# A change to a kernel

A Trainium2 kernel in Tile for eight cores. Each change is traced through the code before it is run; then its result is given, and at the end why.

## The inputs

From the reference program:

~~~python
D_MODEL = 2048
BATCH = 1
SEQ = 512
DEPTH = 1
CTX_LEN = 256
GRID_W = 64
N_MIXERS = 2
N_HEADS = 16
HEAD_DIM = D_MODEL // N_HEADS
WIN_ROWS = 8
WIN_COLS = 16
Q_COLS = 16
K_COLS = Q_COLS + WIN_COLS
POOL_WINDOWS = (2, 4, 8, 16)
N_POOL_GROUPS = len(POOL_WINDOWS)
POOL_GROUP = D_MODEL // N_POOL_GROUPS
D_FF = -(-8 * D_MODEL // (3 * 256)) * 256
N_ADA = 6
LN_EPS = 1e-5
DN_ALPHA = (2 * DEPTH) ** 0.25
DN_BETA = (8 * DEPTH) ** -0.25
N_NA_LAYERS = len([i for i in range(DEPTH) if i % N_MIXERS == 0])
N_POOL_LAYERS = DEPTH - N_NA_LAYERS
kernel_name = "hybrid_natten_pool_deepnorm_dit"
_drawn_inputs = setup_float32
def setup_float32(seed: int = 0) -> dict:
    key = jax.random.key(0)
    ks = jax.random.split(key, 20)
    f32 = jnp.float32
    def nrm(k, shape, s):
        return jax.random.normal(k, shape, f32) * s
    v_scale = jnp.concatenate([jnp.ones((2 * D_MODEL,), f32), jnp.full((D_MODEL,), DN_BETA, f32)])
    return {
        "x": nrm(ks[0], (BATCH, SEQ, D_MODEL), 1.0),
        "c": nrm(ks[1], (BATCH, D_MODEL), 1.0),
        "ctx": nrm(ks[2], (BATCH, CTX_LEN, D_MODEL), 1.0),
        "c_ctx": nrm(ks[3], (D_MODEL,), 1.0),
        "ada_w": nrm(ks[4], (DEPTH, D_MODEL, N_ADA * D_MODEL), 0.5 * D_MODEL ** -0.5),
        "ada_b": nrm(ks[5], (DEPTH, N_ADA * D_MODEL), 0.02),
        "ln_mix_g": 1.0 + nrm(ks[6], (DEPTH, D_MODEL), 0.02),
        "ln_mix_b": nrm(ks[7], (DEPTH, D_MODEL), 0.02),
        "ln_ffn_g": 1.0 + nrm(ks[8], (DEPTH, D_MODEL), 0.02),
        "ln_ffn_b": nrm(ks[9], (DEPTH, D_MODEL), 0.02),
        "na_w_qkv": nrm(ks[10], (N_NA_LAYERS, D_MODEL, 3 * D_MODEL), D_MODEL ** -0.5) * v_scale,
        "na_w_o": nrm(ks[11], (N_NA_LAYERS, D_MODEL, D_MODEL), DN_BETA * D_MODEL ** -0.5),
        "na_rpb": nrm(ks[12], (N_NA_LAYERS, N_HEADS, 2 * WIN_ROWS - 1, 2 * WIN_COLS - 1), 0.1),
        "pool_w": nrm(ks[13], (N_POOL_LAYERS, N_POOL_GROUPS, POOL_GROUP, POOL_GROUP), DN_BETA * POOL_GROUP ** -0.5),
        "pool_scale": 1.0 + nrm(ks[14], (N_POOL_LAYERS, D_MODEL), 0.05),
        "ffn_w_in": nrm(ks[15], (DEPTH, D_MODEL, 2 * D_FF), D_MODEL ** -0.5),
        "ffn_w_out": nrm(ks[16], (DEPTH, D_FF, D_MODEL), DN_BETA * D_FF ** -0.5),
    }
def setup_float32(seed=0):
    import zlib
    import numpy as np
    out = dict(_drawn_inputs(seed))
    spreads = {}
    factors = {'ctx': 7.255,
     'c_ctx': 3.069,
     'ada_b': 6.55,
     'ln_mix_g': 2.779,
     'ln_mix_b': 2.808,
     'ln_ffn_g': 23.764,
     'ln_ffn_b': 22.959,
     'na_rpb': 200.0}
    for name, (base, spread) in spreads.items():
        noise = np.random.default_rng([zlib.crc32(name.encode()), seed]).standard_normal(out[name].shape)
        drawn = base * np.exp(spread * noise) if base else spread * noise
        out[name] = __import__('jax').numpy.asarray(drawn.astype(out[name].dtype))
    for name, factor in factors.items():
        out[name] = (out[name] * factor).astype(out[name].dtype)
    return out
def setup_inputs():
    return {k: jnp.asarray(v).astype(jnp.bfloat16) for k, v in setup_float32(0).items()}
~~~

## The kernel

This version passes the check below.

~~~python
from contextlib import ExitStack
import concourse.bass as bass
from concourse import mybir
AXES = ("core_a", "core_b", "hbm")
GROUPS = [list(range(8))]
BF = mybir.dt.bfloat16
F32 = mybir.dt.float32
ACTF = mybir.ActivationFunctionType
ALU = mybir.AluOpType
ENG = mybir.EngineType
AX = mybir.AxisListType
ALPHA = 2.0 ** 0.25
EPS = 1e-5
NEG = -1e30
D = 2048
KT = 16
FF = 704
NWARM = 6
def input_shard_spec():
    return {
        "na_rpb": (None, AXES, None, None),
        "na_w_o": (None, None, AXES),
        "ffn_w_out": (None, AXES, None),
    }
def kernel(tc, ins, outs):
    nc = tc.nc
    out = outs[0]
    with ExitStack() as st:
        pp = st.enter_context(tc.sbuf_pool(name="persist", bufs=1))
        ps = st.enter_context(tc.psum_pool(name="psum", bufs=1))
        dp = st.enter_context(tc.tile_pool(name="dram", bufs=1, space=bass.MemoryType.DRAM))
        est = ExitStack()
        ep = est.enter_context(tc.sbuf_pool(name="early", bufs=1))
        def bank(shape, dt=F32, name="bk"):
            return ps.tile(shape, dt, tag="b", bufs=6, name=name)
        def abank(shape, dt=F32, name="ab"):
            return ps.tile(shape, dt, tag="a", bufs=2, name=name)
        st.enter_context(tc.manual_schedule(engines={ENG.PE, ENG.SP, ENG.Activation, ENG.DVE}))
        pid = nc.sync.partition_id()
        trig = []
        def xchg(dst, src, stream, **kw):
            with tc.collective(replica_groups=GROUPS, shared_outs=[dst], sems=1, stream=stream) as cc_:
                (recv,) = cc_.sems
                inc = cc_.remote_dma_broadcast_einops(dst, src, remote_sem=recv, **kw)
                trig.append(cc_.last_trigger)
                cc_.wait_inc(recv, inc, acquire=[dst])
        identf = pp.tile([128, 128], F32, name="identf")
        onesf = pp.tile([128, 128], F32, name="onesf")
        ident = pp.tile([128, 128], BF, name="ident")
        anti = pp.tile([128, 128], BF, name="anti")
        rep16 = pp.tile([16, 128], BF, name="rep16")
        sel8 = pp.tile([8, 128], BF, name="sel8")
        blkq = pp.tile([128, 128], F32, name="blkq")
        nblkq = pp.tile([128, 128], F32, name="nblkq")
        epsr = pp.tile([128, 128], F32, name="epsr")
        onef = pp.tile([128, 1], F32, name="onef")
        ones_row = pp.tile([1, 128], BF, name="ones_row")
        neghalf = pp.tile([128, 4], F32, name="neghalf")
        pad = pp.tile([16, 2, 64], BF, name="pad")
        mk16 = pp.tile([16, 3, 32], BF, name="mk16")
        c_sb = pp.tile([128, 2, 16], BF, name="c_sb")
        nc.scalar.dma_start(out=c_sb[:, 0, :], in_=ins["c"][0].rearrange("(p t) -> p t", t=16))
        nc.scalar.dma_start(out=c_sb[:, 1, :], in_=ins["c_ctx"].rearrange("(p t) -> p t", t=16))
        nc.gpsimd.memset(pad[:], 0.0)
        nc.gpsimd.memset(ones_row[:], 1.0)
        nc.gpsimd.memset(onesf[:], 1.0)
        nc.gpsimd.affine_select(out=ident[:], in_=onesf[:], pattern=[[1, 128]], compare_op=ALU.is_equal,
                                fill=0.0, base=0, channel_multiplier=-1)
        nc.gpsimd.affine_select(out=anti[:], in_=onesf[:], pattern=[[1, 128]], compare_op=ALU.is_equal,
                                fill=0.0, base=-127, channel_multiplier=1)
        nc.gpsimd.affine_select(out=rep16[:], in_=onesf[0:16, :], pattern=[[0, 8], [1, 16]], compare_op=ALU.is_equal,
                                fill=0.0, base=0, channel_multiplier=-1)
        nc.gpsimd.affine_select(out=sel8[:], in_=onesf[0:8, :], pattern=[[0, 16], [1, 8]], compare_op=ALU.is_equal,
                                fill=0.0, base=0, channel_multiplier=-1)
        nc.gpsimd.affine_select(out=identf[:], in_=onesf[:], pattern=[[1, 128]], compare_op=ALU.is_equal,
                                fill=0.0, base=0, channel_multiplier=-1)
        nc.gpsimd.memset(blkq[:], 1.0 / D)
        nc.gpsimd.affine_select(out=blkq[:], in_=blkq[:], pattern=[[-8, 16], [0, 8]], compare_op=ALU.is_ge,
                                fill=0.0, base=0, channel_multiplier=1)
        nc.gpsimd.affine_select(out=blkq[:], in_=blkq[:], pattern=[[8, 16], [0, 8]], compare_op=ALU.is_ge,
                                fill=0.0, base=7, channel_multiplier=-1)
        nc.gpsimd.memset(neghalf[:], -0.5)
        nc.gpsimd.memset(epsr[:], EPS / 128)
        nc.gpsimd.memset(onef[:], 1.0)
        nc.gpsimd.tensor_scalar(nblkq[:], blkq[:], -1.0, None, ALU.mult)
        nc.gpsimd.memset(mk16[:], 0.0)
        for s, j in ((0, 0), (1, 1), (2, 3)):
            m = mk16[:, s, :]
            if j == 1:
                nc.gpsimd.affine_select(out=m, in_=m, pattern=[[1, 32]], compare_op=ALU.is_ge, fill=NEG,
                                        base=-15, channel_multiplier=1)
                nc.gpsimd.affine_select(out=m, in_=m, pattern=[[-1, 32]], compare_op=ALU.is_ge, fill=NEG,
                                        base=30, channel_multiplier=-1)
            elif j == 0:
                nc.gpsimd.affine_select(out=m, in_=m, pattern=[[1, 32]], compare_op=ALU.is_ge, fill=NEG,
                                        base=-7, channel_multiplier=1)
                nc.gpsimd.affine_select(out=m[:, 16:32], in_=m[:, 16:32], pattern=[[-1, 16]], compare_op=ALU.is_ge,
                                        fill=NEG, base=22 - 16, channel_multiplier=-1)
            else:
                nc.gpsimd.affine_select(out=m[:, 0:16], in_=m[:, 0:16], pattern=[[1, 16]], compare_op=ALU.is_ge,
                                        fill=NEG, base=-23, channel_multiplier=1)
                nc.gpsimd.affine_select(out=m, in_=m, pattern=[[-1, 32]], compare_op=ALU.is_ge, fill=NEG,
                                        base=38, channel_multiplier=-1)
        nc.scalar.dma_start(out=pad[0:15, :, 16:47], in_=ins["na_rpb"][0].rearrange("h d x -> d h x"))
        adaw = ins["ada_w"][0].rearrange("(p t) (s c) -> p t s c", t=16, s=6)
        adab = ins["ada_b"].rearrange("o (s c) -> o s c", s=6)
        cols = bass.ds(pid * 256, 256)
        ada1 = []
        def load_ada1(i):
            for s in range(2):
                t = ep.tile([128, 4, 256], BF, tag="ada", bufs=12, name="ada1")
                if i < 3:
                    nc.sync.dma_start(out=t[:], in_=adaw[:, 4 * i:4 * i + 4, s, cols])
                ada1.append(t)
            if i == 3:
                for u in range(2):
                    for s in range(2):
                        nc.sync.dma_start(out=ada1[6 + s][:, 2 * u:2 * u + 2],
                                          in_=adaw[:, 12 + 2 * u:14 + 2 * u, s, cols])
        xs = ep.tile([128, 4, 256], BF, name="xs")
        cs = ep.tile([128, 2, 256], BF, name="cs")
        abrow = pp.tile([1, 6, 256], BF, name="abrow")
        load_ada1(0)
        nc.sync.dma_start(out=xs[:], in_=ins["x"][0].rearrange("(t p) d -> p t d", p=128)[:, :, cols])
        load_ada1(1)
        load_ada1(2)
        nc.sync.dma_start(out=abrow[:], in_=adab[:, :, cols])
        load_ada1(3)
        wq_d = ins["na_w_qkv"][0].rearrange("(k p) (s c) -> k p s c", p=128, s=3)
        wqkv = ep.tile([128, KT, 3, 256], BF, name="wqkv")
        KORD = [2 * R + i for i in range(2) for R in range(8)]
        nc.sync.dma_start(out=cs[:], in_=ins["ctx"][0].rearrange("(t p) d -> p t d", p=128)[:, :, cols])
        scr = dp.tile([2, 16, 64], BF, name="scr")
        th = pp.tile([128, 2, 16], F32, name="th")
        nc.scalar.activation(th[:], c_sb[:], ACTF.Tanh, scale=0.5)
        nc.scalar.dma_start(out=scr[:].rearrange("h d x -> d h x"), in_=pad[:])
        wload = [nc.sync.dma_start(out=wqkv[:, kt], in_=wq_d[kt, :, :, cols]) for kt in KORD[:10]]
        bt = pp.tile([128, 2, 512], BF, name="bt")
        sap = scr[:]
        for h in range(2):
            src = bass.AP(sap.tensor, sap.offset + 1024 * h, [[64, 8], [1, 16], [1, 512]])
            nc.sync.dma_start(out=bt[:, h], in_=src)
        lnv = pp.tile([8, 4, 256], BF, name="lnv")
        for i, n in enumerate(("ln_mix_g", "ln_mix_b", "ln_ffn_g", "ln_ffn_b")):
            nc.sync.dma_start(out=lnv[:, i], in_=ins[n][0].rearrange("(q f) -> q f", q=8))
        for kt in KORD[10:]:
            nc.sync.dma_start(out=wqkv[:, kt], in_=wq_d[kt, :, :, cols])
        sc = pp.tile([128, 16, 2], BF, name="sc")
        s1 = pp.tile([128, 2, 16], F32, name="s1")
        nc.vector.scalar_tensor_tensor(s1[:], th[:], 1.0, c_sb[:], ALU.add, ALU.mult)
        nc.vector.tensor_scalar(sc[:].rearrange("p t v -> p v t"), s1[:], 0.5, None, ALU.mult)
        scf = pp.tile([128, 16], F32, name="scf")
        nc.vector.tensor_scalar(scf[:], s1[:, 0], 0.5, None, ALU.mult)
        onesb = pp.tile([128, 128], BF, name="onesb")
        nc.gpsimd.memset(onesb[:], 1.0)
        scr_b = ep.tile([128, 6, 128], BF, name="scr_b")
        nc.vector.tensor_copy(scr_b[:], sc[:, 10:16, 0:1].to_broadcast([128, 6, 128]))
        pm = abank([128, 2, 2, 2], name="pm")
        pts = [bank([128, 768], BF, name=f"pt{i}") for i in range(2)]
        first = True
        for t in range(16):
            for s in range(2):
                for i in range(2):
                    nc.tensor.matmul(pm[:, s, i], ada1[2 * (t // 4) + s][:, t % 4, i * 128:(i + 1) * 128], sc[:, t, :],
                                     start=first, stop=False, skip_group_check=True)
                    first = False
            if t == 7:
                for i in range(2):
                    for q in range(4):
                        nc.tensor.transpose(pts[i][:, q * 128:(q + 1) * 128], xs[:, q, i * 128:(i + 1) * 128],
                                            ident[:])
        for s in range(2):
            for i in range(2):
                nc.tensor.matmul(pm[:, s, i], abrow[:, s, i * 128:(i + 1) * 128], ones_row[:, 0:2],
                                 start=False, stop=True, skip_group_check=True)
        hx = [ep.tile([128, 8, 512], BF, name=f"hx{i}") for i in range(2)]
        hxc = [ep.tile([128, 8, 256], BF, name=f"hxc{i}") for i in range(2)]
        hm = [ep.tile([128, 512], BF, name=f"hm{i}") for i in range(2)]
        hc = [ep.tile([128, 256], BF, name=f"hc{i}") for i in range(2)]
        def x_send(i):
            ho = hm[i][:].rearrange("p (o r c) -> p r o c", o=8, r=8)
            pi = pts[i][:, 0:512].rearrange("p (r o c) -> p r o c", r=8, o=8)
            nc.vector.tensor_copy(ho[:, 0:4], pi[:, 0:4])
            nc.scalar.copy(ho[:, 4:8], pi[:, 4:8])
            xchg(hx[i][:], hm[i][:], "j2" if i else "j0", repeat="R p f -> S p R f")
        x_send(0)
        mods = pp.tile([128, 8], F32, name="mods")
        mod = pp.tile([128, 8, 8], F32, name="mod")
        nc.scalar.copy(mods[:, 0:4], pm[:, 0].rearrange("p i v -> p (i v)"))
        mop = nc.vector.tensor_scalar(mods[:, 4:8], pm[:, 1].rearrange("p i v -> p (i v)"), 1.0, None, ALU.add)
        tc.add_manual_dep(wload[1].ins, mop.ins.name,
                          mybir.DependencyInfo(mybir.DependencyClass.Sync, mybir.DependencyReason.DATA),
                          reason="weights behind the parameter gather")
        xchg(mod[:], mods[:], "j2", repeat="R p f -> S p R f")
        for i in range(2):
            for q in range(2):
                nc.tensor.transpose(pts[i][:, 512 + q * 128:640 + q * 128], cs[:, q, i * 128:(i + 1) * 128], ident[:])
        def warm(n, rhs=None):
            pw = abank([128, 512], name="pw")
            rhs = g2r[:, 0:2].rearrange("p t f -> p (t f)") if rhs is None else rhs
            for _ in range(n):
                nc.tensor.matmul(pw[:], ident[:], rhs, start=True, stop=True)
        warm(NWARM, xs[:, 0:2].rearrange("p t f -> p (t f)"))
        def c_send(i):
            (nc.scalar.copy if i else nc.vector.tensor_copy)(hc[i][:], pts[i][:, 512:768])
            xchg(hxc[i][:], hc[i][:], "j3" if i else "j1", repeat="R p f -> S p R f")
        ada2 = []
        for t in range(16):
            a = ep.tile([128, 4, 256], BF, tag="ada", bufs=12, name="ada2")
            nc.sync.dma_start(out=a[:], in_=adaw[:, t, 2:6, cols])
            ada2.append(a)
        wo = pp.tile([128, KT, 256], BF, name="wo")
        for i in range(8):
            nc.sync.dma_start(out=wo[:, 2 * i:2 * i + 2],
                              in_=ins["na_w_o"][0].rearrange("(k p) c -> p k c", p=128)[:, 2 * i:2 * i + 2])
        xres = pp.tile([128, 4, 256], BF, name="xres")
        nc.sync.dma_start(out=xres[:], in_=ins["x"][0][bass.ds(pid * 64, 64), :].rearrange(
            "(j a) (q f) -> (a q) j f", j=4, q=8))
        win = pp.tile([128, KT, 2 * FF], BF, name="win")
        win_d = ins["ffn_w_in"][0].rearrange("(k p) (s c) -> k p s c", p=128, s=2)
        for u in range(2):
            for kt in range(KT):
                nc.sync.dma_start(out=win[:, kt, 352 * u:352 * u + 352],
                                  in_=win_d[kt, :, 0, bass.ds(pid * FF + 352 * u, 352)])
                nc.sync.dma_start(out=win[:, kt, FF + 64 + 320 * u:FF + 384 + 320 * u],
                                  in_=win_d[kt, :, 1, bass.ds(pid * FF + 320 * u, 320)])
        nc.sync.dma_start(out=win[:, :, FF:FF + 64],
                          in_=win_d.rearrange("k p s c -> p k s c")[:, :, 1, bass.ds(pid * FF + 640, 64)])
        pmk = abank([128, 96], name="pmk")
        nc.tensor.matmul(pmk[:], rep16[:], mk16[:].rearrange("c s k -> c (s k)"), start=True, stop=True)
        mk = pp.tile([128, 3, 32], BF, name="mk")
        nc.vector.tensor_copy(mk[:].rearrange("p s k -> p (s k)"), pmk[:])
        pk = [bank([128, 512], name=f"pk{h}") for h in range(2)]
        pv = [bank([128, 2, 256], name=f"pv{g}") for g in range(2)]
        pkc = pvc = None
        def mods_of(kt, v):
            R, a = kt // 2, 2 * (kt % 2) + v
            return mod[:, R, a:a + 1], mod[:, R, 4 + a:5 + a]
        biast = pp.tile([128, 2, 3, 4, 64], BF, name="biast")
        def bias_tiles(after):
            OFF = (0, -8, -16)
            for h in range(2):
                btv = bt[:, h].rearrange("p (r x) -> p r x", x=64)
                for s in range(3):
                    for (slot, ok, n) in (((0, 0, 4),) if s != 1 else ((0, 3, 1), (1, 0, 3))):
                        x0 = 16 + OFF[s] + 8 * ok
                        for u in range(n):
                            op = nc.gpsimd.tensor_tensor(
                                out=biast[:, h, s, slot + u].rearrange("p (r c) -> p r c", c=8),
                                in0=btv[:, :, x0 + 8 * u:x0 + 8 * u + 8],
                                in1=mk[:, s, 8 * (ok + u):8 * (ok + u) + 8].unsqueeze(1).to_broadcast([128, 8, 8]),
                                op=ALU.add)
                            for a_ in after:
                                tc.add_manual_dep(op.ins, a_.ins.name,
                                                  mybir.DependencyInfo(mybir.DependencyClass.NoSync,
                                                                       mybir.DependencyReason.DATA),
                                                  reason="bias tiles behind the gathers")
        NDV = 10
        acc = ep.tile([128, 1024], F32, name="acc")
        accb = ep.tile([128, 1024], BF, name="accb")
        def ada2_dve(t):
            w = ada2[t][:].rearrange("p s c -> p (s c)")
            if t == 0:
                nc.vector.tensor_scalar(acc[:], w, scf[:, t:t + 1], None, ALU.mult)
            else:
                dst = accb if t == NDV - 1 else acc
                nc.vector.scalar_tensor_tensor(dst[:], w, scf[:, t:t + 1], acc[:], ALU.mult, ALU.add)
        lnb = pp.tile([128, 4, 256], F32, name="lnb")
        lna = pp.tile([128, 2, 256], F32, name="lna")
        def ln_vec():
            for i in range(2):
                pl = abank([128, 512], name="pl")
                nc.tensor.matmul(pl[:], sel8[:], lnv[:, 2 * i:2 * i + 2].rearrange("q s f -> q (s f)"), start=True,
                                 stop=True)
                nc.scalar.copy(lnb[:, 2 * i:2 * i + 2].rearrange("q s f -> q (s f)"), pl[:])
                if i == 0:
                    nc.scalar.mul(lna[:].rearrange("q s f -> q (s f)"), pl[:], ALPHA)
        for n0 in (0, 8):
            if n0:
                for n_ in range(8, 16):
                    hx_k = hx[1][:, n_ - 8]
                    sh_, sc_ = mods_of(KORD[n_], 0)
                    nc.vector.tensor_scalar(hx_k, hx_k, sc_, sh_, ALU.mult, ALU.add)
                for t in range(NDV):
                    ada2_dve(t)
            for n_ in range(n0, n0 + 8):
                kt = KORD[n_]
                s_, e_ = n_ == 0, n_ == KT - 1
                hx_k = hx[kt % 2][:, kt // 2]
                sh_, sc_ = mods_of(kt, 0)
                if n0 == 0:
                    nc.vector.tensor_scalar(hx_k, hx_k, sc_, sh_, ALU.mult, ALU.add)
                for h in range(2):
                    nc.tensor.matmul(pk[h][:], wqkv[:, kt, 1, h * 128:(h + 1) * 128], hx_k, start=s_, stop=e_)
                for g in range(4):
                    nc.tensor.matmul(pv[g // 2][:, g % 2], hx_k[:, g * 128:(g + 1) * 128], wqkv[:, kt, 2],
                                     start=s_ and g % 2 == 0, stop=e_, skip_group_check=True)
                if n_ == 2:
                    c_send(0)
                elif n_ == 3:
                    x_send(1)
                elif n_ == 5:
                    c_send(1)
                    del pts[:]
                    bias_tiles(trig[-2:])
            if n0:
                ln_vec()
            else:
                pkc = bank([128, 2, 256], name="pkc")
                pvc = bank([128, 2, 256], name="pvc")
            for n_ in range(n0, n0 + 8):
                kt = KORD[n_]
                s_, e_ = n_ == 0, n_ == KT - 1
                hc_k = hxc[kt % 2][:, kt // 2]
                sh_, sc_ = mods_of(kt, 1)
                nc.scalar.activation(hc_k, hc_k, ACTF.Identity, scale=sc_, bias=sh_)
                for h in range(2):
                    nc.tensor.matmul(pkc[:, h], wqkv[:, kt, 1, h * 128:(h + 1) * 128], hc_k, start=s_ and h == 0,
                                     stop=e_, skip_group_check=True)
                for g in range(2):
                    nc.tensor.matmul(pvc[:, g], hc_k[:, g * 128:(g + 1) * 128], wqkv[:, kt, 2],
                                     start=s_ and g == 0, stop=e_, skip_group_check=True)
        kT = pp.tile([128, 2, 512], BF, name="kT")
        kcT = pp.tile([128, 2, 256], BF, name="kcT")
        V = pp.tile([128, 4, 256], BF, name="V")
        Vm = pp.tile([128, 2, 256], BF, name="Vm")
        Vc = pp.tile([128, 2, 256], BF, name="Vc")
        nc.scalar.copy(kT[:, 0], pk[0][:])
        nc.scalar.copy(kT[:, 1], pk[1][:])
        nc.scalar.copy(V[:, 0:2], pv[0][:])
        nc.scalar.copy(V[:, 2:4], pv[1][:])
        nc.scalar.copy(kcT[:], pkc[:])
        nc.scalar.copy(Vc[:], pvc[:])
        nc.gpsimd.tensor_copy(Vm[0:64, 0], V[0:64, 2])
        nc.gpsimd.tensor_copy(Vm[64:128, 0], V[64:128, 0])
        nc.gpsimd.tensor_copy(Vm[0:64, 1], V[0:64, 3])
        nc.gpsimd.tensor_copy(Vm[64:128, 1], V[64:128, 1])
        qT = pp.tile([128, 2, 512], BF, name="qT")
        SCL = 128.0 ** -0.5
        pqs = {}
        def q_unit(hf, h, u):
            if u == 0:
                pqs[hf, h] = abank([128, 256], name="pq")
            pq = pqs[hf, h]
            for n_ in range(4 * u, 4 * u + 4):
                kt = KORD[n_]
                nc.tensor.matmul(pq[:], wqkv[:, kt, 0, h * 128:(h + 1) * 128],
                                 hx[kt % 2][:, kt // 2, hf * 256:(hf + 1) * 256], start=n_ == 0, stop=n_ == KT - 1)
            if u == 3:
                for jj in range(2):
                    j = 2 * hf + jj
                    qo = qT[:, h, j * 128:(j + 1) * 128].rearrange("p (r o c) -> p o r c", r=8, o=2)
                    qi = pq[:, jj * 128:(jj + 1) * 128].rearrange("p (o r c) -> p o r c", r=8, o=2)
                    if jj == 0:
                        nc.scalar.mul(qo, qi, SCL)
                    else:
                        nc.vector.tensor_scalar(qo, qi, SCL, None, ALU.mult)
        def q_head(hf, h):
            for u in range(4):
                q_unit(hf, h, u)
        oTs = [pp.tile([128, 2, 128], BF, name=f"oTs{j}") for j in range(4)]
        ST = {}
        def att_s(j, h, post=True):
            s = bank([128, 512], name="sc_ps")
            qv = qT[:, h, j * 128:(j + 1) * 128]
            ko = kT[:, h].rearrange("p (o x) -> p o x", o=8)
            nc.tensor.matmul(s[:, 256:512], qv, kcT[:, h], start=True, stop=True)
            if j in (0, 3):
                o0 = 0 if j == 0 else 4
                nc.tensor.matmul(s[:, 0:256], qv, ko[:, o0:o0 + 4], start=True, stop=False)
            else:
                o0 = 1 if j == 1 else 3
                nc.tensor.matmul(s[:, 0:64], qv, ko[:, o0 + 3], start=True, stop=False)
                nc.tensor.matmul(s[:, 64:256], qv, ko[:, o0:o0 + 3], start=False, stop=False)
            sl = (0, 1, 1, 2)[j]
            nc.tensor.matmul(s[:, 0:256], anti[:], biast[:, h, sl].rearrange("p o x -> p (o x)"), start=False,
                             stop=True)
            ST[j, h] = s
            if post:
                att_p(j, h)
        def att_p(j, h):
            s = ST[j, h]
            nm = pp.tile([128, 1], F32, tag="nm", bufs=4, name="nm")
            nc.vector.tensor_reduce(nm[:], s[:], AX.X, ALU.max, negate=True)
            P = pp.tile([128, 512], BF, tag="P", bufs=4, name="P")
            rs = pp.tile([128, 1], F32, tag="rs", bufs=4, name="rs")
            nc.scalar.activation(P[:], s[:], ACTF.Exp, bias=nm[:], accum_out=rs[:])
            ST[j, h] = (P, rs)
        def att_n(j, h):
            P, rs = ST[j, h]
            ri = pp.tile([128, 1], F32, tag="ri", bufs=4, name="ri")
            nc.vector.reciprocal(ri[:], rs[:])
            nc.vector.tensor_scalar(P[:], P[:], ri[:], None, ALU.mult)
        def att_t(j, h):
            P, rs = ST[j, h]
            pt = bank([128, 512], BF, name="ptp")
            for t in range(4):
                nc.tensor.transpose(pt[:, t * 128:(t + 1) * 128], P[:, t * 128:(t + 1) * 128], ident[:])
            PT = pp.tile([128, 512], BF, tag="PT", bufs=2, name="PT")
            nc.scalar.copy(PT[:], pt[:])
            ST[j, h] = PT
        def att_o(j, h):
            PT = ST.pop((j, h))
            hs = slice(h * 128, (h + 1) * 128)
            tl = [(V[:, 0, hs], V[:, 1, hs]), (Vm[:, 0, hs], V[:, 1, hs]), (Vm[:, 1, hs], V[:, 2, hs]),
                  (V[:, 2, hs], V[:, 3, hs])][j]
            po = bank([128, 128], name="po")
            vs = [tl[0], tl[1], Vc[:, 0, hs], Vc[:, 1, hs]]
            for t in range(4):
                nc.tensor.matmul(po[:], vs[t], PT[:, t * 128:(t + 1) * 128], start=t == 0, stop=t == 3)
            nc.vector.tensor_copy(oTs[j][:, h], po[:])
        psm = [None, None]
        def ada2_unit(t):
            if t == NDV:
                psm[:] = [abank([128, 512], name=f"a2{i}") for i in range(2)]
            for i in range(2):
                nc.tensor.matmul(psm[i][:], scr_b[:, t - NDV], ada2[t][:, 2 * i:2 * i + 2].rearrange("p s c -> p (s c)"),
                                 start=t == NDV, stop=False)
            if t == 15:
                for i in range(2):
                    nc.tensor.matmul(psm[i][:], onesb[:], accb[:, 512 * i:512 * i + 512], start=False, stop=False)
                for i in range(2):
                    nc.tensor.matmul(psm[i][:], ones_row[:],
                                     abrow[:, 2 + 2 * i:4 + 2 * i].rearrange("p s c -> p (s c)"), start=False,
                                     stop=True)
        a2r = pp.tile([128, 2, 256], F32, name="a2r")
        g1r = pp.tile([128, 256], F32, name="g1r")
        g2r = pp.tile([128, 8, 256], BF, name="g2r")
        A2 = pp.tile([128, 256], F32, name="A2")
        B2 = pp.tile([128, 256], F32, name="B2")
        def ada2_send():
            a2s = pp.tile([16, 2, 256], F32, name="a2s")
            g2s = pp.tile([128, 256], BF, name="g2s")
            nc.scalar.copy(g1r[:], psm[0][:, 0:256])
            nc.vector.tensor_copy(a2s[:, 0], psm[0][0:16, 256:512])
            nc.vector.tensor_scalar(a2s[:, 1], psm[1][0:16, 0:256], 1.0, None, ALU.add)
            nc.scalar.copy(g2s[:], psm[1][:, 256:512])
            xchg(a2r[:], a2s[:], "j2", repeat="R a s f -> S (a R) s f")
            xchg(g2r[:], g2s[:], "j3", repeat="R p f -> S p R f")
        def ln_mods():
            nc.vector.tensor_tensor(A2[:], lnb[:, 0], a2r[:, 1], ALU.mult)
            nc.vector.tensor_tensor(B2[:], lnb[:, 1], a2r[:, 1], ALU.mult)
            nc.vector.tensor_tensor(B2[:], B2[:], a2r[:, 0], ALU.add)
        oTr, ysd = {}, {}
        yrec = [pp.tile([128, 2, 256], BF, name=f"yr{i}") for i in range(2)]
        def gather_o(j):
            oTr[j] = pp.tile([128, 8, 256], BF, tag="oTr", bufs=2, name="oTr")
            xchg(oTr[j][:], oTs[j][:].rearrange("p h t -> p (h t)"), f"j{j}", repeat="R p f -> S p R f")
        def wo_j(j):
            py = bank([128, 256], name="py")
            for k in range(KT):
                nc.tensor.matmul(py[:], oTr[j][:, k // 2, (k % 2) * 128:(k % 2 + 1) * 128], wo[:, k], start=k == 0,
                                 stop=k == KT - 1)
            ysd[j] = pp.tile([128, 256], BF, tag="ysd", bufs=2, name="ysd")
            nc.vector.tensor_tensor(ysd[j][:], py[:], g1r[:], ALU.mult)
            xchg(yrec[j // 2][:, j % 2], ysd[j][:], f"j{j}", rearrange="R (S a) f -> S (a R) f")
        A = [(0, 0), (0, 1), (1, 0), (1, 1)]
        B = [(2, 0), (2, 1), (3, 0), (3, 1)]
        q_head(0, 0)
        q_head(0, 1)
        att_s(*A[0])
        ada2_unit(10)
        ada2_unit(11)
        att_s(*A[1])
        att_n(*A[0])
        ada2_unit(12)
        ada2_unit(13)
        att_t(*A[0])
        att_s(*A[2])
        att_n(*A[1])
        ada2_unit(14)
        ada2_unit(15)
        ada2_send()
        att_t(*A[1])
        att_o(*A[0])
        att_s(*A[3])
        att_n(*A[2])
        q_unit(1, 0, 0)
        q_unit(1, 0, 1)
        att_t(*A[2])
        att_o(*A[1])
        gather_o(0)
        att_n(*A[3])
        q_unit(1, 0, 2)
        q_unit(1, 0, 3)
        att_t(*A[3])
        att_o(*A[2])
        q_unit(1, 1, 0)
        att_o(*A[3])
        gather_o(1)
        q_unit(1, 1, 1)
        q_unit(1, 1, 2)
        wo_j(0)
        ln_mods()
        q_unit(1, 1, 3)
        est.close()
        LN = {}
        def ln_in(key, y_ap, nj, res, alpha):
            st0 = pp.tile([128, 1], F32, tag="lns0", bufs=2, name="lns0")
            st1 = pp.tile([128, 1], F32, tag="lns1", bufs=2, name="lns1")
            sq = pp.tile([128, nj, 256], BF, tag=f"lnq{nj}", bufs=1, name="lnq")
            if res is None:
                t = y_ap
            else:
                t = pp.tile([128, nj, 256], F32, tag=f"lnt{nj}", bufs=2, name="lnt")
            for jj in range(nj):
                if res is None:
                    nc.vector.tensor_reduce(st0[:], t[:, jj], AX.X, ALU.add)
                else:
                    nc.vector.scalar_tensor_tensor(t[:, jj], res[:, jj], alpha, y_ap[:, jj], ALU.mult, ALU.add,
                                                   accum_out=st0[:])
                nc.scalar.activation(sq[:, jj], t[:, jj], ACTF.Square, accum_out=st1[:])
            LN[key] = (t, st0, st1)
        def ln_stat(key, nj):
            t, st0, st1 = LN[key]
            pst = abank([128, 3], name="pst")
            nc.tensor.matmul(pst[:, 2:3], epsr[:], onef[:], start=True, stop=False, skip_group_check=True)
            nc.tensor.matmul(pst[:, 0:1], nblkq[:], st0[:], start=False, stop=True, skip_group_check=True)
            nc.tensor.matmul(pst[:, 1:2], blkq[:], st0[:], start=False, stop=True, skip_group_check=True)
            nc.tensor.matmul(pst[:, 2:3], blkq[:], st1[:], start=False, stop=True, skip_group_check=True)
            mv = pp.tile([128, 3], F32, tag="lnm", bufs=2, name="lnm")
            nc.vector.tensor_copy(mv[:], pst[:])
            ve = pp.tile([128, 1], F32, tag="lnve", bufs=2, name="lnve")
            nc.vector.scalar_tensor_tensor(ve[:], mv[:, 0:1], mv[:, 1:2], mv[:, 2:3], ALU.mult, ALU.add)
            rstd = pp.tile([128, 1], F32, tag="lnr", bufs=2, name="lnr")
            nc.gpsimd.tensor_tensor(out=rstd[:], in0=ve[:], in1=neghalf[:, 0:1], op=ALU.pow)
            LN[key] = (t, mv, rstd)
        def ln_out(key, nj, outs_):
            t, mv, rstd = LN[key]
            us = {}
            for n_, (dst, g, b) in enumerate(outs_):
                for jj in range(nj):
                    u = pp.tile([128, 256], F32, tag=f"lnu{n_}", bufs=2, name="lnu")
                    nc.vector.scalar_tensor_tensor(u[:], t[:, jj], mv[:, 0:1], g, ALU.add, ALU.mult)
                    us[jj] = u
                for jj in range(nj):
                    op = nc.vector.scalar_tensor_tensor(dst[:, jj], us[jj][:], rstd[:, jj:jj + 1], b, ALU.mult,
                                                        ALU.add)
            return op
        h2b = {}
        def ln1_a(j):
            hf, jj = j // 2, j % 2
            ln_in(("m", j), yrec[hf][:, jj:jj + 1], 1, xres[:, j:j + 1], ALPHA)
        def ln1_b(j):
            ln_stat(("m", j), 1)
        def ln1_c(j):
            h2b[j] = pp.tile([128, 1, 256], BF, tag="h2b", bufs=2, name="h2b")
            ln_out(("m", j), 1, [(h2b[j], A2[:], B2[:])])
        def ln1_d(j):
            hf, jj = j // 2, j % 2
            pt = abank([128, 2, 128], BF, name="pth")
            for i in range(2):
                nc.tensor.transpose(pt[:, i], h2b[j][:, 0, i * 128:(i + 1) * 128], ident[:])
            hs = pp.tile([128, 2, 8, 16], BF, tag="hs", bufs=2, name="hs")
            nc.scalar.copy(hs[:].rearrange("p i q a -> p i a q"), pt[:].rearrange("p i (a q) -> p i a q", q=8))
            xchg(h2r[hf][:, jj].rearrange("p R i q a -> p R (i q a)"), hs[:].rearrange("p i q a -> p (i q a)"),
                 f"j{j}", repeat="R p f -> S p R f")
        def ln1_e(j):
            hf, jj = j // 2, j % 2
            ln_out(("m", j), 1, [(x1a[hf][:, jj:jj + 1], lna[:, 0], lna[:, 1])])
        ln1_a(0)
        wo_j(1)
        ln1_b(0)
        ln1_c(0)
        ln1_a(1)
        lp = st.enter_context(tc.sbuf_pool(name="late", bufs=1, reuse_waits="tile"))
        wout = lp.tile([128, 6, D], BF, name="wout")
        wout_d = ins["ffn_w_out"][0]
        for m in range(6):
            r0 = m * 128 if m < 5 else FF - 128
            for s in range(4):
                nc.sync.dma_start(out=wout[:, m, s * 512:(s + 1) * 512],
                                  in_=wout_d[r0:r0 + 128, s * 512:(s + 1) * 512])
        x1a = [lp.tile([128, 2, 256], F32, name=f"x1{i}") for i in range(2)]
        h2r = [lp.tile([128, 2, 8, 2, 8, 16], BF, name=f"h2r{i}") for i in range(2)]
        aT = [lp.tile([128, 6, 2, 8, 16], BF, name=f"aT{i}") for i in range(2)]
        for i in range(2):
            nc.vector.memset(aT[i][0:64, 5], 0.0)
        def ffn_in(hf, m):
            pg = bank([128, 2, 256], name="pg")
            sg = lp.tile([128, 256], F32, tag="sg", bufs=2, name="sg")
            def rhs(kt):
                return h2r[hf][:, :, :, kt % 2, kt // 2]
            if m < 5:
                for s in range(2):
                    c0 = (0, FF + 64)[s] + m * 128
                    for kt in range(KT):
                        nc.tensor.matmul(pg[:, s], win[:, kt, c0:c0 + 128], rhs(kt), start=kt == 0, stop=kt == KT - 1)
                nc.scalar.activation(sg[:], pg[:, 0], ACTF.Silu)
                nc.vector.tensor_tensor(aT[hf][:, m].rearrange("p j R a -> p (j R a)"), sg[:], pg[:, 1], ALU.mult)
            else:
                for kt in range(KT):
                    nc.tensor.matmul(pg[:, 0], win[:, kt, 640:768], rhs(kt), start=kt == 0, stop=kt == KT - 1)
                nc.scalar.activation(sg[64:128], pg[0:64, 0], ACTF.Silu)
                nc.vector.tensor_tensor(aT[hf][64:128, m].rearrange("p j R a -> p (j R a)"), sg[64:128],
                                        pg[64:128, 0], ALU.mult)
        y2r, fins = {}, {}
        def ffn_out(j):
            hf, jj = j // 2, j % 2
            y2 = lp.tile([128, 8, 256], BF, tag="y2", bufs=2, name="y2")
            cut = [(0, 512), (512, 512), (1024, 512)] + ([(1536, 256), (1792, 256)] if j == 3 else [(1536, 512)])
            for c0, w in cut:
                po = bank([128, w], name="po2")
                for m in range(6):
                    nc.tensor.matmul(po[:], aT[hf][:, m, jj].rearrange("p R a -> p (R a)"), wout[:, m, c0:c0 + w],
                                     start=m == 0, stop=m == 5)
                nc.vector.tensor_tensor(y2[:].rearrange("p q f -> p (q f)")[:, c0:c0 + w], po[:],
                                        g2r[:].rearrange("p q f -> p (q f)")[:, c0:c0 + w], ALU.mult)
            rc = lp.tile([128, 8, 256], BF, tag="rc", bufs=2, name="rc")
            xchg(rc[:], y2[:], f"j{j}", rearrange="R (S a) q f -> S (a q) R f")
            y2r[j] = rc
        oview = out[0].rearrange("(R j a) (q f) -> j (a q) R f", R=8, j=4, q=8)
        def fin_a(j, on_pe):
            hf, jj = j // 2, j % 2
            if on_pe:
                pr = bank([128, 1, 256], name="pr")
                nc.tensor.matmul(pr[:, 0], identf[:], x1a[hf][:, jj], start=True, stop=False)
                for R in range(8):
                    nc.tensor.matmul(pr[:, 0], ident[:], y2r[j][:, R], start=False, stop=R == 7)
                ln_in(("f", j), pr, 1, None, 1.0)
            else:
                pr = lp.tile([128, 1, 256], F32, tag="prs", bufs=1, name="prs")
                nc.vector.tensor_reduce(pr[:, 0], y2r[j][:].rearrange("p R f -> p f R"), AX.X, ALU.add)
                ln_in(("f", j), pr, 1, x1a[hf][:, jj:jj + 1], 1.0)
        def fin_b(j):
            ln_stat(("f", j), 1)
            ob = lp.tile([128, 1, 256], BF, tag="ob", bufs=2, name="ob")
            obop = ln_out(("f", j), 1, [(ob, lnb[:, 2], lnb[:, 3])])
            fin = lp.tile([128, 8, 256], BF, tag="fin", bufs=2, name="fin")
            xchg(fin[:], ob[:, 0], f"j{j}", repeat="R p f -> S p R f")
            fins[j] = (obop, nc.sync.dma_start(out=oview[j], in_=fin[:]))
        att_s(*B[0], post=False)
        ln1_d(0)
        att_s(*B[1], post=False)
        ln1_b(1)
        att_p(*B[0])
        ln1_c(1)
        att_s(*B[2], post=False)
        ln1_d(1)
        att_p(*B[1])
        att_n(*B[0])
        att_s(*B[3], post=False)
        att_p(*B[2])
        att_n(*B[1])
        att_t(*B[0])
        att_p(*B[3])
        att_n(*B[2])
        ffn_in(0, 0)
        att_t(*B[1])
        att_o(*B[0])
        att_n(*B[3])
        att_t(*B[2])
        att_o(*B[1])
        gather_o(2)
        ffn_in(0, 1)
        att_t(*B[3])
        att_o(*B[2])
        att_o(*B[3])
        gather_o(3)
        ln1_e(0)
        ln1_e(1)
        ffn_in(0, 2)
        wo_j(2)
        wo_j(3)
        ln1_a(2)
        ffn_in(0, 3)
        ln1_b(2)
        ln1_c(2)
        ln1_a(3)
        ffn_in(0, 4)
        ln1_d(2)
        ln1_b(3)
        ln1_c(3)
        ffn_in(0, 5)
        ln1_d(3)
        ln1_e(2)
        ln1_e(3)
        ffn_out(0)
        ffn_out(1)
        ffn_in(1, 0)
        ffn_in(1, 1)
        fin_a(0, False)
        ffn_in(1, 2)
        fin_b(0)
        fin_a(1, False)
        ffn_in(1, 3)
        ffn_in(1, 4)
        fin_b(1)
        ffn_in(1, 5)
        ffn_out(2)
        ffn_out(3)
        fin_a(2, True)
        fin_b(2)
        fin_a(3, True)
        fin_b(3)
        tc.add_manual_dep(fins[2][1].ins, fins[3][0].ins.name,
                          mybir.DependencyInfo(mybir.DependencyClass.Sync, mybir.DependencyReason.DATA),
                          reason="store behind the last gather")
~~~

## The check

Each version is built for the chip and then run in the instruction-level simulator with its race detector on. The run must end, and the outputs must be finite and agree with the reference within bounds. A version can fail by a data race, a semaphore race, a deadlock, NaN or inf, wrong values, a read of memory that it has not written, or a refusal by the build. The simulator fills memory that was never written with NaN and refuses most reads of bytes that still belong to an earlier tile. Tile gives a tile its slot at its first write; tiles of one tag take their slots in the order in which the code first writes them, while other ready work may be reordered; a deadlock over slots is found when the kernel is built.

## Change 1, to the kernel above

~~~diff
--- before.py
+++ after.py
@@ -197,7 +197,7 @@
                 nc.tensor.transpose(pts[i][:, 512 + q * 128:640 + q * 128], cs[:, q, i * 128:(i + 1) * 128], ident[:])
         def warm(n, rhs=None):
             pw = abank([128, 512], name="pw")
-            rhs = g2r[:, 0:2].rearrange("p t f -> p (t f)") if rhs is None else rhs
+            rhs = wo[:, 0:2].rearrange("p t f -> p (t f)") if rhs is None else rhs
             for _ in range(n):
                 nc.tensor.matmul(pw[:], ident[:], rhs, start=True, stop=True)
         warm(NWARM, xs[:, 0:2].rearrange("p t f -> p (t f)"))
@@ -281,6 +281,10 @@
                     hx_k = hx[1][:, n_ - 8]
                     sh_, sc_ = mods_of(KORD[n_], 0)
                     nc.vector.tensor_scalar(hx_k, hx_k, sc_, sh_, ALU.mult, ALU.add)
+                for n_ in range(8, 16):
+                    hc_k = hxc[1][:, n_ - 8]
+                    sh_, sc_ = mods_of(KORD[n_], 1)
+                    nc.scalar.activation(hc_k, hc_k, ACTF.Identity, scale=sc_, bias=sh_)
                 for t in range(NDV):
                     ada2_dve(t)
             for n_ in range(n0, n0 + 8):
@@ -313,7 +317,8 @@
                 s_, e_ = n_ == 0, n_ == KT - 1
                 hc_k = hxc[kt % 2][:, kt // 2]
                 sh_, sc_ = mods_of(kt, 1)
-                nc.scalar.activation(hc_k, hc_k, ACTF.Identity, scale=sc_, bias=sh_)
+                if n0 == 0:
+                    nc.scalar.activation(hc_k, hc_k, ACTF.Identity, scale=sc_, bias=sh_)
                 for h in range(2):
                     nc.tensor.matmul(pkc[:, h], wqkv[:, kt, 1, h * 128:(h + 1) * 128], hc_k, start=s_ and h == 0,
                                      stop=e_, skip_group_check=True)
@@ -428,15 +433,16 @@
         g2r = pp.tile([128, 8, 256], BF, name="g2r")
         A2 = pp.tile([128, 256], F32, name="A2")
         B2 = pp.tile([128, 256], F32, name="B2")
+        g2s = pp.tile([128, 256], BF, name="g2s")
+        def g2_send():
+            xchg(g2r[:], g2s[:], "j0", repeat="R p f -> S p R f")
         def ada2_send():
             a2s = pp.tile([16, 2, 256], F32, name="a2s")
-            g2s = pp.tile([128, 256], BF, name="g2s")
             nc.scalar.copy(g1r[:], psm[0][:, 0:256])
             nc.vector.tensor_copy(a2s[:, 0], psm[0][0:16, 256:512])
             nc.vector.tensor_scalar(a2s[:, 1], psm[1][0:16, 0:256], 1.0, None, ALU.add)
             nc.scalar.copy(g2s[:], psm[1][:, 256:512])
             xchg(a2r[:], a2s[:], "j2", repeat="R a s f -> S (a R) s f")
-            xchg(g2r[:], g2s[:], "j3", repeat="R p f -> S p R f")
         def ln_mods():
             nc.vector.tensor_tensor(A2[:], lnb[:, 0], a2r[:, 1], ALU.mult)
             nc.vector.tensor_tensor(B2[:], lnb[:, 1], a2r[:, 1], ALU.mult)
@@ -459,40 +465,37 @@
         q_head(0, 0)
         q_head(0, 1)
         att_s(*A[0])
+        att_s(*A[1])
+        att_n(*A[0])
         ada2_unit(10)
         ada2_unit(11)
-        att_s(*A[1])
-        att_n(*A[0])
         ada2_unit(12)
-        ada2_unit(13)
         att_t(*A[0])
         att_s(*A[2])
         att_n(*A[1])
-        ada2_unit(14)
-        ada2_unit(15)
-        ada2_send()
+        ada2_unit(13)
         att_t(*A[1])
         att_o(*A[0])
         att_s(*A[3])
         att_n(*A[2])
-        q_unit(1, 0, 0)
-        q_unit(1, 0, 1)
+        ada2_unit(14)
         att_t(*A[2])
         att_o(*A[1])
         gather_o(0)
         att_n(*A[3])
-        q_unit(1, 0, 2)
-        q_unit(1, 0, 3)
+        ada2_unit(15)
         att_t(*A[3])
         att_o(*A[2])
-        q_unit(1, 1, 0)
+        ada2_send()
+        q_unit(1, 0, 0)
         att_o(*A[3])
         gather_o(1)
-        q_unit(1, 1, 1)
-        q_unit(1, 1, 2)
+        for u in range(1, 4):
+            q_unit(1, 0, u)
         wo_j(0)
         ln_mods()
-        q_unit(1, 1, 3)
+        wo_j(1)
+        q_head(1, 1)
         est.close()
         LN = {}
         def ln_in(key, y_ap, nj, res, alpha):
@@ -559,7 +562,6 @@
             hf, jj = j // 2, j % 2
             ln_out(("m", j), 1, [(x1a[hf][:, jj:jj + 1], lna[:, 0], lna[:, 1])])
         ln1_a(0)
-        wo_j(1)
         ln1_b(0)
         ln1_c(0)
         ln1_a(1)
@@ -645,6 +647,7 @@
         att_t(*B[0])
         att_p(*B[3])
         att_n(*B[2])
+        g2_send()
         ffn_in(0, 0)
         att_t(*B[1])
         att_o(*B[0])
~~~

### Trace

1. Hunks in order.
- `warm`: the default `rhs` becomes `wo[:, 0:2]` instead of `g2r[:, 0:2]`.
- K/V pass: the eight ScalarE activations on `hxc[1]` move to the head of the `n0 == 8` pass; the old place gains `if n0 == 0:`.
- `g2s` is created outside `ada2_send`; its exchange into `g2r` moves to `g2_send` and from stream "j3" to "j0".
- First attention half: `ada2_unit(10..15)`, `ada2_send` and the `q_unit(1, …)` calls are reordered. PSUM tags "a" (2 slots) and "b" (6 slots) are involved.
- `wo_j(1)` moves ahead of `q_head(1, 1)` and `est.close()`.
- `g2_send()` is called before `ffn_in(0, 0)`.

2. Does `warm` read `wo` too early? The only printed call is `warm(NWARM, xs[:, 0:2]...)`, which passes `rhs`. The default is never evaluated, so neither `wo` nor `g2r` is touched there.

3. Are the moved activations on the right slices? `KORD[8]` is 1, `KORD[11]` is 7, `KORD[15]` is 15. The old code used `hxc[kt % 2][:, kt // 2]`: `hxc[1][:, 0]`, `hxc[1][:, 3]`, `hxc[1][:, 7]`. The new `hxc[1][:, n_ - 8]` gives 0, 3, 7. The parameters come from `mods_of(KORD[n_], 1)`, as before: for kt = 7, R = 3, a = 3, columns 3 and 7. In the pass `n0 == 0`, `KORD[0..7]` are even, so `hxc[0]` is scaled by the kept line. Each slice is scaled exactly once, and the later matmuls read `hc_k` after it, a dependency that Tile tracks.

4. Can ScalarE now block something that the arrival of `hxc[1]` needs? `c_send(1)` runs at `n_ == 5` of the first pass; its `nc.scalar.copy` into `hc[1]` stands earlier in ScalarE's order. After the activations come the `ln_vec` copies from `pl`. TensorE's `pl` matmuls follow the second x loop, which needs `hx[1]`, scaled on VectorE. The `pkc` matmuls follow `ln_vec` on TensorE and need the earlier activations. Every edge points backward in the written order; there is no cycle.

5. Do the "ada" loads still move? There are 8 `ada1` and 16 `ada2` tiles over 12 slots. `ada2[0..3]` take the four unused slots, `ada2[4..11]` those of `ada1`, `ada2[12..15]` those of `ada2[0..3]`. The latter are released by `ada2_dve(0..3)`, which come right after the `hx[1]` scaling and wait for no ScalarE activation of the new block. `ada2_unit(12)` on TensorE then finds its data, since all ten `ada2_dve` precede the first softmax work on VectorE.

6. Tag "a" is the tight one. `ada2_unit(10)` creates both `psm` tiles, holding both slots until `ada2_send`. Which abank is first written in between? The calls from unit 10 to `ada2_send` are `att_t`, `att_s`, `att_n`, `att_o`, `gather_o(0)` and units 11 to 15. `att_s`, `att_t` and `att_o` use `bank`; `gather_o` uses SBUF. None is an abank. Before them, the two `pq` tiles of `q_head(0, 0)` and `q_head(0, 1)` are released by their copies into `qT`.

7. The next abank is `pq` in `q_unit(1, 0, 0)`, placed after `ada2_send()`. Its slot waits for the copies into `g1r` and `a2s[:, 0]` (psm[0]). The other slot is released by `a2s[:, 1]` and `g2s`. On ScalarE those stand behind the `PT` copy of `att_t(A[3])`; on VectorE behind `att_o(A[2])`'s copy. TensorE has issued both producers already, and `att_o(A[3])` comes later. Had the `q_unit` stayed among the units, both slots would have been full; the order printed avoids that.

8. Are the `psm` sums intact? Unit 10 has `start=t == NDV`; units 11 to 15 follow with `start=False`, and at 15 the `accb` and `abrow` matmuls close the groups. Other groups start between them, and the Trainium skill's PSUM page says a first matmul clears written-bits over its whole bank. Each `psm` tile is [128, 512] F32, 2048 bytes, a full bank, so no other tile's `start=True` lies in it. `scr_b[:, t - NDV]` runs 0 to 5 as before.

9. Tag "b": `pk`, `pv`, `pkc`, `pvc` fill six slots, and the ScalarE copies into `kT`, `V`, `kcT`, `Vc` release them before the softmax. Then `s(A0)`, `s(A1)`, `ptp(A0)`, `s(A2)`, `ptp(A1)`, `po(A0)`, `s(A3)` follow. `s(A3)`, seventh, takes `s(A0)`'s slot, released by the Exp of A0, far earlier on ScalarE. `PT` has 2 slots: `att_t(A[2])` takes A0's after `att_o(A[0])`, and `att_t(A[3])` A1's after `att_o(A[1])`. Both hold. `P`, `nm`, `rs`, `ri` have four slots for A, and B comes after all of A.

10. `wo_j(1)` earlier: `oTr[1]` is sent by `gather_o(1)`, after `att_o(A[3])`. `g1r` is written in `ada2_send`. `ysd` has two slots for j = 0 and 1; j = 2 comes later. `py` is a "b" tile read by VectorE. VectorE runs `wo_j(0)`, `ln_mods`, `wo_j(1)`, then the copies of `q_head(1, 1)`. `ln_mods` waits for `a2r`, whose sources on every core are written earlier in the same order, so cores cannot wait on each other in a ring. `lnb` comes from `ln_vec`.

11. Early pool: `q_head(1, 1)` is the last reader of `wqkv` and `hx`, and precedes `est.close()`. `wo_j(1)` uses only persistent tiles. The "late" pool then waits for releases that are already queued. `qT[:, 1, 256:512]` is complete before `att_s(*B[1])`.

12. `g2r`: who writes before the first read? With `warm` changed, the only reader is `ffn_out`. `g2s` is written in `ada2_send` and `g2_send()` runs before `ffn_in(0, 0)`; `ffn_out(0)` comes after `ffn_in(0, 5)`, and `cc_.wait_inc(recv, inc, acquire=[dst])` orders the read after arrival. `g2s` has the same shape and pool, one write, one send: no overwrite while in flight.

13. Stream "j0" now carries `ln1_d(0)`, then `g2_send`, then `ffn_out(0)`. Could the receipts mix? Each `xchg` opens its own collective with `sems=1` and waits on its own `recv`. How the builder assigns and reuses those semaphores is not printed. The destination `g2r` has no earlier use, and `ffn_out(0)` multiplies by `g2r` before sending `y2`, so on each core it follows the receipt of g2. Nothing printed shows `ln1_d(0)` and `g2_send` sharing a destination or counter.

14. Weighing: arithmetic is unchanged, slots close, and data precede reads. The riskiest new access is the first write of `pq` against the two long-lived `psm` banks, closed by `ada2_send()` standing before `q_unit(1, 0, 0)`; the second is the g2 exchange on "j0", closed by its own `recv`. A pass is forecast, with semaphore handling per stream the remaining doubt.

Verdict before the run: it passes the check (chance of passing: 88 in 100).

### Result

The version passed the check.

## Why change 1 passed

A near version deadlocked:

~~~text
concourse.bass_interp.DeadlockException: Deadlock detected!
Tile pq_898 (needed by I-899, InstMatmult from kernel.py::352) is waiting for a slot of tag 'a' of pool 'psum' (bufs=2); all of that tag's slots are held by a20_800, a21_801.
If the tiles on a line above must be live at the same time, raise bufs= for their tag or give some of them another tag.
Core 0, ins I-900, InstMatmult from kernel.py::352 deadlocked waiting for instruction I-899, InstMatmult from kernel.py::352 to start in instruction I-900
Core 0, ins I-901, InstMatmult from kernel.py::352 deadlocked waiting for instruction I-900, InstMatmult from kernel.py::352 to start in instruction I-901
[cut]
~~~

From that version to this one:

~~~diff
--- before.py
+++ after.py
@@ -487,8 +487,8 @@
         att_t(*A[3])
         att_o(*A[2])
+        ada2_send()
         q_unit(1, 0, 0)
         att_o(*A[3])
         gather_o(1)
-        ada2_send()
         for u in range(1, 4):
             q_unit(1, 0, u)
~~~

The tightest place is tag 'a', with `bufs=2`. `ada2_unit(10)` puts `a20` and `a21` in both slots, and their releases come from `ada2_send`, whose VectorE reads are `a2s[:, 0]` for `psm[0]` and `a2s[:, 1]` for `psm[1]`. The next tile of that tag is `pq`, in `q_unit(1, 0, 0)`.

In the passing order `ada2_send()` precedes that unit. Its VectorE reads stand behind work whose matmuls TensorE has already been given, the last being `att_o(*A[2])`.

The near version put `att_o(*A[3])` and `gather_o(1)` between the unit and `ada2_send()`. The code then closes a ring under `manual_schedule`. `pq` waits for a slot. The matmuls of `att_o(*A[3])` stand behind `pq` on TensorE. The copy into `oTs[1]` waits for those matmuls. The `a2s` reads that free both slots stand behind that copy on VectorE.

The message confirms the start of the ring: `pq_898` waits and the slots "are held by a20_800, a21_801". The VectorE part of the ring is read from the printed order, since the log is cut; moving `ada2_send()` alone removed the deadlock. The rule is that a tile waits for a slot, while all of its tag's slots are held, until an earlier tile's last use releases one; the message states the waiting, the code the order.

On a chip. No chip run of this version is shown, and a pass in the simulator leaves that open.

The trace in hindsight. The forecast was right, and step 7 decided it: `ada2_send` frees both slots behind VectorE work whose producers TensorE already has. It left unsaid that putting `att_o(A[3])` between `q_unit(1, 0, 0)` and the send closes a ring.

Step 11, "`wo_j(1)` uses only persistent tiles", is false: `py` comes from `bank`, in pool "psum". Its conclusion about `est.close()` stands.

Step 13, "Stream "j0" now carries `ln1_d(0)`, then `g2_send`, then `ffn_out(0)`", is incomplete: `x_send(0)`, `gather_o(0)`, `wo_j(0)` and `fin_b(0)` also use "j0".

Step 13 left semaphore reuse by the builder open as unprinted; the pass settles that for the simulator only.

To carry over. When work is reordered around accumulators that fill every slot of a PSUM tag, check that the reads freeing them do not stand, on their in-order engine, behind a copy whose matmuls come after the next tile of that tag.
